# A change to a kernel

A Trainium2 kernel in Tile. Each change is traced through the code before it is run; then its result is given, and at the end why.

## The inputs

From the reference program:

~~~python
D_MODEL = 2048
BATCH = 1
SEQ = 512
DEPTH = 1
SGU_WIDTH = D_MODEL // 2
SGU_CHUNK = 128
SGU_GROUPS = 8
SGU_GROUP_DIM = SGU_WIDTH // SGU_GROUPS
HY_WIDTH = D_MODEL // 2
HY_ORDER = 2
HY_SHORT = 3
HY_EMB = 33
HY_BANDS = (HY_EMB - 1) // 2
HY_FILTER_HIDDEN = 64
HY_DIRS = 2
HY_DECAY_TARGET = 1e-2
HY_FAST_DECAY = 0.3
HY_SLOW_DECAY = 1.5
HY_FILTER_INIT_SCALE = 0.05
N_BRANCHES = 2
D_FF = 4 * D_MODEL
IN_WIDTH = 2 * SGU_WIDTH + (HY_ORDER + 1) * HY_WIDTH + N_BRANCHES * D_MODEL
N_MOD = 6
DEEPNORM_ALPHA = (2.0 * DEPTH) ** 0.25
DEEPNORM_BETA = (8.0 * DEPTH) ** -0.25
LN_EPS = 1e-5
kernel_name = "hybrid_gmlp_hyena_deepnorm_adaln_block"
~~~

The reference program's inputs, by name, type and shape:

~~~text
x: float32 [1, 512, 2048]
c: float32 [1, 2048]
w_ada: float32 [1, 2048, 12288]
b_ada: float32 [1, 12288]
w_in: float32 [1, 2048, 9216]
b_in: float32 [1, 9216]
sgu_ln_g: float32 [1, 1024]
sgu_ln_b: float32 [1, 1024]
sgu_w: float32 [1, 8, 128, 128]
sgu_b: float32 [1, 8, 128]
hy_conv_w: float32 [1, 3, 3072]
hy_conv_b: float32 [1, 3072]
hy_w1: float32 [1, 33, 64]
hy_b1: float32 [1, 64]
hy_w2: float32 [1, 64, 64]
hy_b2: float32 [1, 64]
hy_freq: float32 [1, 64]
hy_w3: float32 [1, 64, 4096]
hy_skip: float32 [1, 2, 1024]
w_branch_a: float32 [1, 1024, 2048]
w_branch_b: float32 [1, 1024, 2048]
w_o: float32 [1, 2048, 2048]
b_o: float32 [1, 2048]
ln1_g: float32 [1, 2048]
ln1_b: float32 [1, 2048]
w_m1: float32 [1, 2048, 8192]
b_m1: float32 [1, 8192]
w_m2: float32 [1, 8192, 2048]
b_m2: float32 [1, 2048]
ln2_g: float32 [1, 2048]
ln2_b: float32 [1, 2048]
~~~

## The kernel

This version passes the check below. Parts that the changes do not touch are left out, as marked.

~~~python
import math
from contextlib import ExitStack
import numpy as np
import concourse.bass as bass
import concourse.tile as tile
from concourse import mybir
from concourse._compat import with_exitstack
from concourse.masks import make_identity
F32 = mybir.dt.float32
F32R = mybir.dt.float32r
AF = mybir.ActivationFunctionType
OP = mybir.AluOpType
PSUM = bass.MemoryType.PSUM
DRAM = bass.MemoryType.DRAM
P = 128
D = 2048
L = 512
KC = D // P
W = 1024
FF = 8192
SLAB = 8
NSLAB = FF // (SLAB * P)
# ... lines 23 to 25 left out
ALPHA = 2.0 ** 0.25
N2 = 2 * L
TWO_PI = 2.0 * math.pi
C1 = 6.28125
C2 = float(np.float32(np.round((TWO_PI - C1) * 2.0 ** 21) / 2.0 ** 21))
C3 = float(np.float32(TWO_PI - C1 - C2))
MAGIC = 1.5 * 2.0 ** 23
@with_exitstack
def block_kernel(ctx: ExitStack, tc: tile.TileContext, t):
    nc = tc.nc
    const = ctx.enter_context(tc.tile_pool(name="const", bufs=1))
    heap = ctx.enter_context(tc.tile_pool(name="heap", bufs=39))
    actp = ctx.enter_context(tc.tile_pool(name="actp", bufs=KC))
    wts = ctx.enter_context(tc.tile_pool(name="wts", bufs=3))
    small = ctx.enter_context(tc.tile_pool(name="small", bufs=2))
    dram = ctx.enter_context(tc.tile_pool(name="dram", bufs=1, space=DRAM))
    psum = ctx.enter_context(tc.tile_pool(name="psum", bufs=8, space=PSUM))
    ALL = slice(0, L)
    HALVES = slice(0, L // 2), slice(L // 2, L)
    def slot(name, dt=F32):
        return heap.tile([P, 512], dt, name=name, tag="slot")
    def slot_pair(name):
        return slot(name + "h", F32R), slot(name + "l", F32R)
    def act_pair(kc):
        both = actp.tile([P, 1024], F32R, name=f"act{kc}", tag="act")
        return both[:, 0:512], both[:, 512:1024]
    def bank(name):
        return psum.tile([P, 512], F32, name=name, tag="bank")
    def f32(ap):
        return ap.bitcast(F32)
    def load(dst, src):
        nc.sync.dma_start(dst, src)
        return dst
    def split(src, hi, lo):
        nc.scalar.copy(hi, src)
        nc.vector.tensor_tensor(lo, src, f32(hi), op=OP.subtract)
    def blocks():
        w_in, w_o, w1, w2 = t["w_in"], t["w_o"], t["w_m1"], t["w_m2"]
        for kp in range(8):
            for cg in (4, 5):
                yield w_in, cg, kp
        def groups():
            for cg in (6, 7, 8, 9, 14):
                yield w_in, cg
            for cg in range(4):
                if cg < 3:
                    yield w_in, 15 + cg
                yield t["w_b"], cg
            for cg in (2, 3, 10, 0, 1):
                yield w_in, cg
            for cg in range(4):
                yield t["w_a"], cg
                if cg < 3:
                    yield w_in, 11 + cg
            for cg in (0, 1, 2, 3, 2, 3):
# ... lines 81 to 87 stand in the diff
        for w, cg in groups():
            for kp in range(w.shape[1]):
                yield w, cg, kp
    class Weights:
        def __init__(self):
            self.blocks = blocks()
            self.raw, self.ready, self.kept, self.used = [], [], {}, set()
            self.ahead, self.done = 1, False
        def load(self):
            w, cg, kp = next(self.blocks, (None, 0, 0))
            if w is None:
                self.done = True
                return
            raw = wts.tile([P, 1024], F32, name="wraw", tag="wraw")
            load(raw, w[cg, kp])
            self.raw.append((raw, (w.name, cg, kp)))
        def tiles(self, what):
            if what[0] == t["w_m2"].name and what[1] >= NSLAB * 4 - 2:
                both = [actp.tile([P, 1024], F32R, name="wkeep", tag="act") for _ in range(2)]
                self.kept[what] = both
                return both
            return [wts.tile([P, 1024], F32R, name=n, tag=n) for n in ("whi", "wlo")]
        def prepare(self):
            while self.raw and len(self.ready) <= self.ahead:
                raw, what = self.raw.pop(0)
                hi, lo = self.tiles(what)
                split(raw, hi, lo)
                self.ready.append((hi, lo, what))
                self.load()
        def take(self, w, cg, kp):
            if (w.name, cg, kp) in self.used:
                return self.kept[w.name, cg, kp]
            self.prepare()
            hi, lo, what = self.ready.pop(0)
            self.used.update(k for k in self.kept if k == what)
            assert what == (w.name, cg, kp), (what, w.name, cg, kp)
# ... lines 124 to 165 stand in the diff
                background.pop(0)()
            yield
    def dense(*args, **kw):
        out = []
        for _ in dense_steps(out, *args, **kw):
            pass
        return out
    def rstd_of(var):
        ve, sd, y, q, r = (small.tile(list(var.shape), F32, name=f"rs{k}", tag=f"rs{k}") for k in range(5))
        nc.vector.tensor_scalar(ve, var, 0.0, LN_EPS, op0=OP.max, op1=OP.add)
        nc.scalar.activation(sd, ve, AF.Sqrt)
        nc.vector.reciprocal(y, sd)
        nc.vector.tensor_mul(q, y, y)
        nc.vector.tensor_mul(q, q, ve)
        nc.vector.tensor_scalar(q, q, -0.5, 1.5, op0=OP.mult, op1=OP.add)
        nc.vector.tensor_mul(r, y, q)
        return r
    def cload(name, shape):
        return load(const.tile(list(shape), F32, name="c_" + name), t[name])
    hw1 = cload("hw1", (EMB, HID))
    featT = load(slot("featT")[:EMB], t["featT"])
    hcol = cload("hcol", (HID, 3))
    hw2 = cload("hw2", (HID, HID))
    bada = cload("bada", (P, 6, KC))
    cond = const.tile([P, D], F32, name="cond")
    for h in range(4):
        c_ = slice(512 * h, 512 * (h + 1))
        load(cond[:, c_], t["c"][:, c_].broadcast_to([P, 512]))
    ident = const.tile([P, P], F32, name="ident")
# ... lines 195 to 202 stand in the diff
        def __init__(self, order, room=lambda: 0):
            self.order, self.raw, self.room = [(m, kc, h) for m, kc in order for h in range(2)], [], room
        def load(self):
            early = sum(r[0] for r in self.raw)
            more = early < min(self.room(), 8)
            if self.order and (more or len(self.raw) - early < 3):
                m, kc, h = self.order.pop(0)
                if more:
                    raw = actp.tile([P, 1024], F32, name="araw", tag="act")
                else:
                    raw = wts.tile([P, 1024], F32, name="araw", tag="araw")
                load(raw, t["ada"][m, kc, h])
                self.raw.append((more, raw, m, kc, h))
        def step(self):
            _, raw, m, kc, h = self.raw.pop(0)
            nc.vector.scalar_tensor_tensor(raw, raw, 1.0, cond[:, 1024 * h:1024 * (h + 1)], op0=OP.mult,
                                           op1=OP.mult, accum_out=dots[:, m, kc, h:h + 1])
            if len(self.raw) < 8:
                self.load()
    def mod_sum(m, kc):
# ... lines 223 to 228 stand in the diff
        def __init__(self, w, x, hid, out):
            self.out = out[:HID]
            ps = bank("flt")
            nc.tensor.matmul(ps[:HID], w, x, start=True, stop=True)
            nc.scalar.activation(self.out, ps[:HID], AF.Identity, bias=hfb[:, hid:hid + 1], scale=hcol[:, 2:3])
        def finish(self):
            s, k = self.out, slot("sine_k")[:HID]
            nc.vector.tensor_scalar(k, s, 1.0 / TWO_PI, MAGIC, op0=OP.mult, op1=OP.add)
            nc.vector.tensor_scalar(k, k, -MAGIC, None, op0=OP.add)
            for c in (C1, C2, C3):
                nc.vector.scalar_tensor_tensor(s, k, -c, s, op0=OP.mult, op1=OP.add)
            nc.vector.tensor_scalar(s, s, math.pi, -math.pi, op0=OP.min, op1=OP.max)
            nc.scalar.activation(s, s, AF.Sin)
            return s
    def table(name, tiles):
        out = [load(slot(name), t[name][i]) for i in range(tiles)]
        def columns(k):
            return out[k // 4][:, k % 4 * P:(k % 4 + 1) * P]
        return columns
    class Forward:
        def __init__(self, src, cs):
            self.src, self.cs = src, cs
        def minus(self, out, a, b):
            if self.cs:
                nc.vector.scalar_tensor_tensor(out, a, -1.0, b, op0=OP.mult, op1=OP.add)
            else:
                nc.vector.tensor_tensor(out, a, b, op=OP.subtract)
        def even(self):
            ee = bank("f_ee")
            nc.tensor.matmul(ee, fc(4 * self.cs), self.src[0], start=True, stop=True)
            self.e0, self.ea = slot("bf_e0"), slot("bf_ea")
            nc.scalar.copy(self.e0, ee)
            self.eo = bank("f_eo")
            nc.tensor.matmul(self.eo, fc(4 * self.cs + 1), self.src[2], start=True, stop=True)
        def odd(self):
            self.o = []
            for cols in ((2, 3), (6, 8)) if self.cs == 0 else ((6, 7), (2, 9)):
                o = bank("f_o")
                for i, k in enumerate(cols):
                    nc.tensor.matmul(o, fc(k), self.src[2 * i + 1], start=(i == 0), stop=(i == 1))
                self.o.append(o)
        def sums(self, tiles):
            nc.vector.tensor_tensor(self.ea, self.e0, self.eo, op=OP.add)
            self.minus(self.e0, self.e0, self.eo)
            for half, e in enumerate((self.ea, self.e0)):
                o = self.o[half]
                nc.vector.tensor_tensor(tiles[half], e, o, op=OP.add)
                self.minus(tiles[2 + half], e, o)
    PARTS = [(o, hf, cs) for o, hf in ((1, 1), (1, 0), (0, 0), (0, 1)) for cs in range(2)]
    class Filters:
        def __init__(self):
            self.one = Sine(hw1, featT, 0, slot("sine"))
            self.a2 = slot("sine")
            nc.gpsimd.memset(self.a2[HID:], 0.0)
            nc.gpsimd.memset(self.a2[HID:HID + 1, 0:1], 1.0)
            self.src, self.raw, self.stores, self.kept, self.win = [], [], [], {}, []
        def middle(self):
            self.two = Sine(hw2, self.one.finish(), 1, self.a2)
        def ready(self):
            self.two.finish()
            self.a2 = self.a2.rearrange("h (p k) -> h k p", k=4)
        def fetch(self, n):
            o, hf, cs = PARTS[n]
            if cs == 0:
                w = [slot("w3") for _ in range(2)]
                for d in range(2):
                    load(w[d][:HID], t["w3"][o, hf, d])
                both = slot("w3p")
                load(both[HID:HID + 1], t["skip"][o, hf:hf + 1])
                self.raw.append((w, both))
            if n in (0, 2):
                for i in (2, 3) if hf else (0, 1):
                    self.win.append(load(actp.tile([P, 1024], F32, name="win", tag="act"), t["win"][i]))
        def mixed(self, n):
            if n % 2 == 0:
                self.w, self.sum = self.raw.pop(0)
                wf, wb = (w[:HID] for w in self.w)
                nc.gpsimd.tensor_tensor(self.sum[:HID], wf, wb, op=OP.add)
                nc.gpsimd.tensor_tensor(wf, wf, wb, op=OP.subtract)
        def taps(self, n):
            hf, cs = PARTS[n][1:]
            k, w = (HID, self.w[0]) if cs else (HID + 1, self.sum)
            src = []
# ... lines 312 to 338 left out
    def first_input(kc, xt):
        mod_sum(slice(0, 2), kc)
        hi, lo = act_pair(kc)
        sc, sh = mod[:, 1, kc:kc + 1], mod[:, 0, kc:kc + 1]
        nc.scalar.activation(hi, xt, AF.Identity, bias=sh, scale=sc)
        nc.scalar.activation(xt, xt, AF.Identity, bias=sh, scale=sc)
        nc.gpsimd.tensor_tensor(lo, xt, f32(hi), op=OP.subtract)
# ... lines 346 to 362 left out
    for s_, c_ in zip(silu, quarters):
        nc.scalar.activation(s_, c_, AF.Sigmoid)
    ada = Modulation(((m, kc) for kc in range(KC) for m in range(2)), lambda: KC - 2 - len(h1) - (4 if flt.win else 0))
    for _ in range(3):
# ... lines 367 to 369 left out
    for s_, c_ in zip(silu, quarters):
        nc.vector.tensor_tensor(c_, c_, s_, op=OP.mult)
# ... lines 372 to 380 left out
        for _ in range(4):
# ... lines 382 to 385 left out
    for _ in range(5):
# ... lines 387 to 390 left out
    for n in range(8):
# ... lines 392 to 399 left out
        sums = flt.transform(n)
# ... lines 401 to 411 left out
    weights.ahead = 2
# ... lines 413 to 415 left out
    for kp in range(8):
# ... lines 417 to 433 left out
        ps = bank("tr")
# ... lines 435 to 439 left out
    class Conv:
        def __init__(self, o, hf):
            self.o, self.hf, self.u, self.c, self.s, self.k = o, hf, [], [], [], []
# ... lines 443 to 465 left out
        def times(self, i):
            ck, sk = self.k[i]
            c_, s_, x = self.c[i], self.s[i], slot("prod")
# ... lines 469 to 474 left out
        def fold(self, part):
            def both(a, b):
# ... lines 477 to 496 left out
        ps = bank("inv")
        for cs in range(2):
            nc.tensor.matmul(ps, ic(4 * cs + COLUMN[cl]), y[cl][cs], start=(cs == 0), stop=(cs == 1))
        nc.vector.tensor_tensor(gate, ps, gate, op=OP.mult)
# ... lines 501 to 504 left out
        ps = bank("inv2")
# ... lines 506 to 514 left out
    def do(f, *args):
        return lambda: f(*args)
# ... lines 517 to 523 left out
    def between(conv):
# ... lines 525 to 532 left out
    def merged(*parts):
        out = {}
        for p_ in parts:
            for k, v in p_.items():
                out.setdefault(k, []).extend(v)
        return out
# ... lines 539 to 542 left out
    def last(conv):
# ... lines 544 to 552 left out
    def gate(branch, cg, stages=None):
        ps = dense(t["w_in"], 10 + 4 * branch + cg, 8, h1, stages=stages)
# ... lines 555 to 562 left out
    for _ in range(3):
# ... lines 564 to 566 left out
    for cg in range(4):
# ... lines 568 to 570 left out
        ps = dense(t["w_b"], cg, 4, Bp)
        for i in range(4):
            nc.vector.tensor_tensor(sg[i], sg[i], ps[i], op=OP.mult)
            mix.append(sg[i])
    zv = [[None, None] for _ in range(4)]
    mv = const.tile([P, 4, 2], F32, name="mv")
    st = const.tile([P, 4, 2, 6], F32, name="st")
    for hf in range(2):
        bb = load(slot("bvb"), t["b_v"][hf:hf + 1].broadcast_to([P, 512]))
        ps = dense(t["w_in"], 2 + hf, 8, h1, by_token=True)
        for i in range(4):
            zv[i][hf] = slot(f"zv{i}{hf}")
            nc.vector.tensor_tensor(zv[i][hf], ps[i], bb, op=OP.add)
        for i in range(4):
            nc.scalar.activation(zv[i][hf], zv[i][hf], AF.Gelu)
        for i in range(4):
            nc.vector.bn_stats(st[:, i, hf], zv[i][hf])
    def normed():
        for i in range(4):
            nc.vector.bn_aggr(mv[:, i], st[:, i])
        return rstd_of(mv[:, :, 1])
    def norm_rows(hf):
        return [load(slot("sln"), t[n][hf:hf + 1].broadcast_to([P, 512])) for n in ("sgu_g", "sgu_lb")]
    def norm(hf, i):
        (lg, lb), z = ln_rows[hf], zv[i][hf]
        nc.vector.tensor_scalar(z, z, mv[:, i, 0:1], rv[:, i:i + 1], op0=OP.subtract, op1=OP.mult)
        nc.vector.tensor_tensor(z, z, lg, op=OP.mult)
        nc.vector.tensor_tensor(z, z, lb, op=OP.add)
    def rows(hf):
        sgu_rows[hf] = load(slot("sw"), t["sgu_w"][hf]), load(slot("sb"), t["sgu_b"][hf:hf + 1].broadcast_to([P, 512]))
    def spatial(hf, k, out):
        sw, sb = sgu_rows[hf]
        s = slice(k * P, (k + 1) * P)
        ps = bank("mix")
        for i in range(4):
            nc.tensor.matmul(ps[:, i * P:(i + 1) * P], zv[i][hf][:, s], sw[:, s], start=True, stop=True)
        m_ = slot("mixed")
        nc.vector.tensor_tensor(m_.rearrange("c (n q) -> c n q", n=4), ps.rearrange("c (n q) -> c n q", n=4),
                                sb[:, None, s].to_broadcast([P, 4, P]), op=OP.add)
        out.append(m_)
    Ap = []
    mixed = [], []
    sgu_rows = [None, None]
    rv = normed()
    ln_rows = [norm_rows(hf) for hf in range(2)]
    stages = {1 + i: [do(norm, 0, i)] for i in range(4)}
    stages.update({5: [do(norm, 1, 0)], 6: [do(norm, 1, 1), do(rows, 0)], 7: [do(norm, 1, 2), do(norm, 1, 3)]})
    sg = gate(0, 0, stages)
    for hf in range(2):
        stages = {k: [do(spatial, k // 3, i, mixed[k // 3]) for i in (2 * (k % 3) - 2, 2 * (k % 3) - 1)]
                  for k in (1, 2, 4, 5)} if hf == 0 else {}
        if hf == 0:
            stages[3] = [do(rows, 1)]
        ps = dense(t["w_in"], hf, 8, h1, stages=stages)
        for i in range(4):
            u, n = slot("u"), 4 * hf + i
            nc.scalar.activation(u, ps[i], AF.Gelu, bias=bin_c[:, n:n + 1], scale=1.0)
            nc.vector.tensor_tensor(mixed[hf][i], mixed[hf][i], u, op=OP.mult)
        for u in mixed[hf]:
            Ap.append(slot_pair("A"))
            split(u, *Ap[-1])
    mp = []
    def parts(kc):
        hi, lo = act_pair(kc)
        split(mix[kc], hi, lo)
        mp.append((hi, lo))
    for cg in range(4):
        if cg:
            sg = gate(0, cg)
        ps = dense(t["w_a"], cg, 4, Ap,
                   stages={k: [do(parts, 3 * k + j) for j in range(3)] for k in range(4)} if cg == 3 else None)
        for i in range(4):
            m_ = mix[4 * cg + i]
            nc.vector.tensor_tensor(sg[i], sg[i], ps[i], op=OP.mult)
            nc.vector.tensor_tensor(m_, m_, sg[i], op=OP.add)
    assert not background
    for m in (2, 4, 3, 5):
# ... lines 648 to 828 stand in the diff
        f = []
        if s:
# ... lines 831 to 868 stand in the diff
        return math.pi * (((2 * k[None, :] + 1) * (4 * p + cl)[:, None]) % (2 * N2)) / N2
    cols = [fn(angles(cl)) for fn in (np.cos, np.sin) for cl in (0, 2, 1, 3)]
    fwd = np.zeros((3, 128, 512), np.float32)
    inv = np.zeros((2, 128, 512), np.float32)
    for i, m in enumerate(cols + [-cols[7], -cols[3]]):
        fwd[i // 4, :, i % 4 * 128:(i % 4 + 1) * 128] = m
        if i < 8:
            inv[i // 4, :, i % 4 * 128:(i % 4 + 1) * 128] = m.T / L
    return fwd, inv
def _features():
    f = np.float32
    tt = np.linspace(0.0, 1.0, L).astype(f)[:, None]
    omega = f(2.0 * math.pi) * np.arange(L, dtype=f)[:, None] / f(L)
    bands = np.linspace(1e-4, (EMB - 1) // 2 - 1, (EMB - 1) // 2).astype(f)[None, :]
    arg = (bands * omega).astype(f)
    feats = np.concatenate([tt, np.cos(arg), -np.sin(arg)], axis=-1).astype(f)
    lo, hi = math.log(1e-2) / 1.5, math.log(1e-2) / 0.3
    deltas = np.abs(np.linspace(lo, hi, W)).astype(f)[None, :]
    win = np.exp((-tt * deltas).astype(f)).astype(f)
    return np.ascontiguousarray(feats.T), win
def _blocks(w, pairs_last=True):
    k, n = w.shape
    a = w.reshape(k // 256, 2, 128, n // 512, 512).transpose(3, 0, 2, 1, 4)
    return np.ascontiguousarray(a).reshape(n // 512, k // 256, 128, 1024)
def _layout(x, c, w_ada, b_ada, w_in, b_in, sgu_ln_g, sgu_ln_b, sgu_w, sgu_b,
            hy_conv_w, hy_conv_b, hy_w1, hy_b1, hy_w2, hy_b2, hy_freq, hy_w3, hy_skip,
            w_branch_a, w_branch_b, w_o, b_o, ln1_g, ln1_b,
            w_m1, b_m1, w_m2, b_m2, ln2_g, ln2_b):
    con = np.ascontiguousarray
    col = lambda v: con(v.reshape(-1, 128).T)
    feats, win = _features()
    fwd, inv = _transforms()
    a = {}
    a["c"] = con(c)
    a["featT"], a["fwd"], a["inv"] = feats, fwd, inv
    a["win"] = con(win.reshape(128, 2, 2, 2, 512).transpose(3, 1, 0, 2, 4)).reshape(4, 128, 1024)
    a["hw1"], a["hw2"] = con(hy_w1[0]), con(hy_w2[0])
    a["hcol"] = con(np.stack([hy_b1[0], hy_b2[0], hy_freq[0]], axis=1))
    a["w3"] = con(hy_w3[0].reshape(HID, 2, 2, 2, 512).transpose(2, 3, 1, 0, 4))
    a["skip"] = con(hy_skip[0].reshape(2, 2, 512))
    a["xT"] = con(x[0].T).reshape(KC, 128, L)
    a["ada"] = con(w_ada[0].T.reshape(6, KC, 128, 2, 1024).transpose(0, 1, 3, 2, 4))
    a["bada"] = con(b_ada[0].reshape(6, KC, 128).transpose(2, 0, 1))
    a["w_in"] = _blocks(w_in[0])
    a["bin"] = col(b_in[0])
    a["b_v"] = con(b_in[0][W:2 * W]).reshape(2, 512)
    cw = np.concatenate([hy_conv_w[0], hy_conv_b[0][None]], axis=0)
    a["hcw"] = con(cw.reshape(4, 24, 128).transpose(2, 1, 0))
    a["sgu_g"], a["sgu_lb"] = con(sgu_ln_g[0]).reshape(2, 512), con(sgu_ln_b[0]).reshape(2, 512)
# ... lines 918 to 925 stand in the diff
    return a
def kernel(**inputs):
    import concourse.bacc as _bacc
    from concourse.bass_utils import run_bass_kernel_spmd as _run
    arrays = _layout(**{k: np.asarray(v) for k, v in inputs.items()})
    nc = _bacc.Bacc("TRN2", target_bir_lowering=False, num_devices=1)
    t, feed = {}, {}
# ... lines 933 to 941 stand in the diff
~~~

## The check

Each version is built for the chip and then run in the instruction-level simulator with its race detector on. The run must end, and the outputs must be finite and agree with the reference within bounds. A version can fail by a data race, a semaphore race, a deadlock, NaN or inf, wrong values, a read of memory that it has not written, or a refusal by the build. The simulator fills memory that was never written with NaN and refuses most reads of bytes that still belong to an earlier tile. Tile gives a tile its slot at its first write; tiles of one tag take their slots in the order in which the code first writes them, while other ready work may be reordered; a deadlock over slots is found when the kernel is built.

## Change 1, to the kernel above

~~~diff
--- before.py
+++ after.py
@@ -81,7 +81,7 @@
                 yield w_o, cg
             for s in range(NSLAB):
                 n = SLAB // 4
-                for cg in range(n) if s else (0, 1, 0, 1):
+                for cg in range(n) if s else (0, 0, 1):
                     yield w1, s * n + cg
                 for cg in (0, 1, 2, 3):
                     yield w2, s * 4 + cg
@@ -124,42 +124,26 @@
             return hi, lo
     weights = Weights()
     background = []
-    def dense_steps(out, w, cg, pairs, act, tok=ALL, by_token=False, stages=None, tail=None):
+    def dense_steps(out, w, cg, pairs, act, tok=ALL, by_token=False, stages=None):
         n = tok.stop - tok.start
         full = [bank(f"d{i}") for i in range(4)]
         out.extend(b[:, :n] for b in full)
-        def products(i, kp, hi, lo):
+        for kp in range(pairs):
+            hi, lo = weights.take(w, cg, kp)
             for j in range(2):
                 kc = 2 * kp + j
                 ah, al = act[kc]
                 first, last = kc == 0, kc == 2 * pairs - 1
-                if by_token:
-                    s = slice(i * P, (i + 1) * P)
-                    c = slice(512 * j, 512 * (j + 1))
-                    terms = (ah[:, s], hi[:, c]), (ah[:, s], lo[:, c]), (al[:, s], hi[:, c])
-                else:
-                    s = slice(512 * j + i * P, 512 * j + (i + 1) * P)
-                    terms = (hi[:, s], ah[:, tok]), (hi[:, s], al[:, tok]), (lo[:, s], ah[:, tok])
-                for m, (a, b) in enumerate(terms):
-                    nc.tensor.matmul(out[i], a, b, start=first and m == 0, stop=last and m == 2)
-                if not tail or kp < pairs - 2:
-                    yield
-        kept = []
-        for kp in range(pairs):
-            hi, lo = weights.take(w, cg, kp)
-            if tail and kp >= pairs - 2:
-                kept.append((kp, hi, lo))
-                if len(kept) == 2:
-                    for i in range(4):
-                        for k_ in kept:
-                            for _ in products(i, *k_):
-                                pass
-                        tail(i, out[i])
-            else:
-                live = [products(i, kp, hi, lo) for i in range(4)]
-                for _ in range(2):
-                    for g in live:
-                        next(g)
+                for i in range(4):
+                    if by_token:
+                        s = slice(i * P, (i + 1) * P)
+                        c = slice(512 * j, 512 * (j + 1))
+                        terms = (ah[:, s], hi[:, c]), (ah[:, s], lo[:, c]), (al[:, s], hi[:, c])
+                    else:
+                        s = slice(512 * j + i * P, 512 * j + (i + 1) * P)
+                        terms = (hi[:, s], ah[:, tok]), (hi[:, s], al[:, tok]), (lo[:, s], ah[:, tok])
+                    for m, (a, b) in enumerate(terms):
+                        nc.tensor.matmul(out[i], a, b, start=first and m == 0, stop=last and m == 2)
             for f in (stages or {}).get(kp, ()):
                 f()
             if background:
@@ -195,8 +179,6 @@
     make_identity(nc, ident)
     inv_d = const.tile([P, 1], F32, name="inv_d")
     nc.vector.memset(inv_d, 1.0 / D)
-    mean4 = const.tile([P, P], F32, name="mean4")
-    nc.vector.memset(mean4, 1.0 / 512.0)
     dots = const.tile([P, 6, KC, 2], F32, name="dots")
     mod = const.tile([P, 6, KC], F32, name="mod")
     class Modulation:
@@ -223,6 +205,7 @@
         nc.vector.tensor_tensor(mod[:, m, kc], dots[:, m, kc, 0], dots[:, m, kc, 1], op=OP.add)
         nc.vector.tensor_tensor(mod[:, m, kc], mod[:, m, kc], bada[:, m, kc], op=OP.add)
     spec = dram.tile([2, 2, 4, 2, P, 512], F32, name="spec")
+    grow = dram.tile([2, D], F32, name="grow")
     hfb = const.tile([HID, 2], F32, name="hfb")
     nc.vector.tensor_scalar(hfb, hcol[:, 0:2], hcol[:, 2:3], None, op0=OP.mult)
     class Sine:
@@ -648,181 +631,154 @@
         mod_sum(m, slice(0, KC))
     for kc in range(12, KC):
         parts(kc)
-    class Norm:
-        def __init__(self):
-            self.s, self.s2, self.shift = slot("ln_s"), slot("ln_s2"), slot("ln_k")
-            self.rs, self.mr = slot("ln_r"), slot("ln_m")
-            self.rest = []
-        def first(self, chunks):
-            tot = slot("ln_t")
-            nc.vector.tensor_tensor(tot, chunks[0], chunks[1], op=OP.add)
-            for c_ in chunks[2:]:
-                nc.vector.tensor_tensor(tot, tot, c_, op=OP.add)
-            ps = bank("ln_shift")
-            nc.tensor.matmul(ps, mean4, tot, start=True, stop=True)
-            nc.scalar.copy(self.shift, ps)
-        def shifted(self, c_, eng=nc.vector):
-            eng.tensor_tensor(c_, c_, self.shift, op=OP.subtract)
-        def add(self, chunks, fresh=False, tok=ALL):
-            s, s2 = self.s[:, tok], self.s2[:, tok]
-            sq = []
-            for c_ in chunks:
-                sq.append(s2 if fresh and not sq else slot("ln_sq")[:, tok])
-                nc.scalar.activation(sq[-1], c_, AF.Square)
-            for i, c_ in enumerate(chunks):
-                if fresh and i == 0:
-                    nc.gpsimd.tensor_copy(s, c_)
-                else:
-                    nc.gpsimd.tensor_tensor(s, s, c_, op=OP.add)
-                    nc.vector.tensor_tensor(s2, s2, sq[i], op=OP.add)
-        def add_one(self, c_, tok):
-            sq = slot("ln_sq")[:, tok]
-            nc.scalar.activation(sq, c_, AF.Square)
-            nc.gpsimd.tensor_tensor(self.s[:, tok], self.s[:, tok], c_, op=OP.add)
-            self.catch_up(tok)
-            self.rest.append(sq)
-        def catch_up(self, tok):
-            for sq in self.rest:
-                nc.vector.tensor_tensor(self.s2[:, tok], self.s2[:, tok], sq, op=OP.add)
-            self.rest = []
-        def sums(self, tok):
-            ps = bank("ln_ps")
-            for k, acc in enumerate((self.s, self.s2)):
-                for i in range(2):
-                    c0 = tok.start + i * P
-                    nc.tensor.matmul(ps[:, 2 * k + i:2 * k + i + 1], acc[:, c0:c0 + P], inv_d, start=True, stop=True)
-            v, m = (small.tile([P, 2], F32, name=f"ln_{k}", tag=f"ln_{k}") for k in "vm")
-            nc.vector.tensor_copy(m, ps[:, 0:2])
-            nc.vector.tensor_mul(v, m, m)
-            nc.vector.tensor_tensor(v, ps[:, 2:4], v, op=OP.subtract)
-            r = rstd_of(v)
-            nc.vector.scalar_tensor_tensor(m, m, -1.0, r, op0=OP.mult, op1=OP.mult)
-            self.cols = r, m
-        def spread(self, tok):
-            ps = bank("ln_b")
-            for k, src in enumerate(self.cols):
-                for i in range(2):
-                    c0 = (2 * k + i) * P
-                    nc.tensor.matmul(ps[:, c0:c0 + P], src[:, i:i + 1].to_broadcast([P, P]), ident,
-                                     start=True, stop=True)
-            nc.scalar.copy(self.rs[:, tok], ps[:, 0:256])
-            nc.scalar.copy(self.mr[:, tok], ps[:, 256:512])
-        def scale(self, x, tok):
-            nc.vector.tensor_tensor(x, x, self.rs[:, tok], op=OP.mult)
-        def move(self, x, tok, eng):
-            eng.tensor_tensor(x, x, self.mr[:, tok], op=OP.add)
     warm = small.tile([P, 1], F32, name="warm", tag="warm")
     nc.scalar.activation(warm, inv_d, AF.Sqrt)
-    cols = cload("cols", (P, 6, KC))
+    cols = cload("cols", (P, 2, KC))
     bm1 = cload("bm1", (P, FF // P))
-    b_o, ln1_g, ln1_b, b_m2, ln2_g, ln2_b = (cols[:, i] for i in range(6))
-    lnc = const.tile([P, 5, KC], F32, name="lnc")
-    gbo, a2, s2, ag, ab = (lnc[:, i] for i in range(5))
-    g1, sc2, sh2, g2 = mod[:, 2], mod[:, 4], mod[:, 3], mod[:, 5]
-    nc.vector.tensor_mul(gbo, g1, b_o)
+    ln1_g, ln1_b = (cols[:, i] for i in range(2))
+    lnc = const.tile([P, 2, KC], F32, name="lnc")
+    a2, s2 = (lnc[:, i] for i in range(2))
+    sc2, sh2 = mod[:, 4], mod[:, 3]
     nc.vector.tensor_mul(a2, ln1_g, sc2)
     nc.vector.tensor_mul(s2, ln1_b, sc2)
     nc.vector.tensor_tensor(s2, s2, sh2, op=OP.add)
-    nc.vector.tensor_scalar(ag, ln1_g, ALPHA, None, op0=OP.mult)
-    nc.vector.tensor_mul(ab, g2, b_m2)
-    nc.vector.scalar_tensor_tensor(ab, ln1_b, ALPHA, ab, op0=OP.mult, op1=OP.add)
-    r1 = []
-    ln1 = Norm()
-    def residual_load(cg):
-        r1.extend(load(slot("xr"), t["xT"][n]) for n in range(4 * cg, 4 * cg + 4))
-    def residual(n):
-        nc.scalar.activation(r1[n], r1[n], AF.Identity, bias=gbo[:, n:n + 1], scale=ALPHA)
-    def gated(ps, gate_, n, tok):
-        x = r1[n][:, tok]
-        nc.vector.scalar_tensor_tensor(x, ps, gate_[:, n:n + 1], x, op0=OP.mult, op1=OP.add)
-        return x
-    def add_to(ln, ps, gate_, cg, count, tok=ALL):
-        xs = [gated(ps[i], gate_, 4 * cg + i, tok) for i in range(4)]
-        if count:
-            ln.add(xs, tok=tok)
-    def add_late(ln, gate_, cg, tok):
-        def late(i, ps):
-            ln.add_one(gated(ps, gate_, 4 * cg + i, tok), tok)
-            if i == 3:
-                ln.catch_up(tok)
-        return late
-    def first_group(ln):
-        ln.first(r1[:4])
-        for x in r1[:4]:
-            ln.shifted(x)
-        ln.add(r1[:4], True)
+    TILES = range(4)
+    COLS = [slice(512 * c, 512 * (c + 1)) for c in range(4)]
+    def gate_rows():
+        both = small.tile([P, 2, KC], F32, name="gcols", tag="gcols")
+        nc.scalar.copy(both[:, 0], mod[:, 2])
+        nc.scalar.copy(both[:, 1], mod[:, 5])
+        ps = bank("gT")
+        nc.tensor.transpose(ps[:2 * KC, :P], both.rearrange("p g k -> p (g k)"), ident)
+        rows_ = slot("gT")
+        nc.scalar.copy(rows_[:2 * KC, :P], ps[:2 * KC, :P])
+        for i in range(2):
+            nc.sync.dma_start(grow[i].rearrange("(k p) -> k p", p=P), rows_[i * KC:(i + 1) * KC, :P])
+    def row(src, name="row"):
+        return load(slot(name), src.broadcast_to([P, 512]))
+    gate_rows()
+    g1_row = [wts.tile([P, 1024], F32, name="g1row", tag="araw") for _ in range(2)]
+    for i, g in enumerate(g1_row):
+        load(g, grow[0:1, 1024 * i:1024 * (i + 1)].broadcast_to([P, 1024]))
+    load(cond, grow[1:2].broadcast_to([P, D]))
+    g1_row = [g1_row[c // 2][:, c % 2 * 512:(c % 2 + 1) * 512] for c in range(4)]
+    g2_row = [cond[:, s] for s in COLS]
+    r = [[None] * 4 for _ in TILES]
+    st1 = const.tile([P, 4, 4, 6], F32, name="st1")
+    st2 = const.tile([P, 4, 4, 6], F32, name="st2")
+    def residual(c):
+        gb = row(t["rows"][0:1, COLS[c]])
+        nc.gpsimd.tensor_scalar(gb, gb, 1.0 / ALPHA, None, op0=OP.mult)
+        nc.gpsimd.tensor_tensor(gb, gb, g1_row[c], op=OP.mult)
+        for i in TILES:
+            r[i][c] = load(slot("r"), t["x"][i][:, COLS[c]])
+            nc.gpsimd.tensor_tensor(r[i][c], r[i][c], gb, op=OP.add)
+    def token_dense(w, cg, pairs, act, tiles=TILES, stages=None):
+        out = {i: bank("t") for i in tiles}
+        for kp in range(pairs):
+            hi, lo = weights.take(w, cg, kp)
+            for j in range(2):
+                kc = 2 * kp + j
+                ah, al = act[kc]
+                c = slice(512 * j, 512 * (j + 1))
+                for i in tiles:
+                    s = slice(i * P, (i + 1) * P)
+                    for m, (a, b) in enumerate(((ah[:, s], hi[:, c]), (ah[:, s], lo[:, c]), (al[:, s], hi[:, c]))):
+                        nc.tensor.matmul(out[i], a, b, start=kc == 0 and m == 0, stop=kc == 2 * pairs - 1 and m == 2)
+            for f in (stages or {}).get(kp, ()):
+                f()
+        return out
+    def gated_1(ps, c, tiles=TILES):
+        for i in tiles:
+            x = slot("gated")
+            nc.vector.tensor_tensor(x, ps[i], g1_row[c], op=OP.mult)
+            nc.vector.scalar_tensor_tensor(r[i][c], r[i][c], ALPHA, x, op0=OP.mult, op1=OP.add)
+            nc.vector.bn_stats(st1[:, i, c], r[i][c])
+    def gated_2(ps, c, tiles=TILES, stats=False):
+        for i in tiles:
+            x = slot("gated")
+            nc.vector.tensor_tensor(x, ps[i], g2_row[c], op=OP.mult)
+            nc.vector.tensor_tensor(r[i][c], r[i][c], x, op=OP.add)
+            if stats:
+                nc.vector.bn_stats(st2[:, i, c], r[i][c])
+    def moments(st, tiles):
+        m = small.tile([P, len(tiles), 2], F32, name="moments", tag="moments")
+        for k, i in enumerate(tiles):
+            nc.vector.bn_aggr(m[:, k], st[:, i])
+        return m[:, :, 0], rstd_of(m[:, :, 1])
     h2 = []
-    def normal_1(k, tok):
-        ln1.scale(r1[k][:, tok], tok)
-        ln1.move(r1[k][:, tok], tok, nc.gpsimd)
-    def second_input(k, tok, between=None):
-        if k == len(h2):
-            h2.append(act_pair(k))
-        x = r1[k][:, tok]
-        hi, lo = (h[:, tok] for h in h2[k])
-        h = slot("h2")[:, tok]
-        nc.gpsimd.tensor_scalar(h, x, a2[:, k:k + 1], s2[:, k:k + 1], op0=OP.mult, op1=OP.add)
-        nc.scalar.activation(hi, x, AF.Identity, bias=s2[:, k:k + 1], scale=a2[:, k:k + 1])
-        if between is not None:
-            normal_1(between, tok)
-        nc.vector.tensor_tensor(lo, h, f32(hi), op=OP.subtract)
-    def normal_both(k, tok):
-        if k < 2:
-            normal_1(k, tok)
-        else:
-            second_input(k - 2, tok, k if k < KC else None)
-    def spread_over(step, tok, first, k0=0, k1=KC, n=2):
-        return {first + i // n: [do(step, k0 + j, tok) for j in range(i, min(i + n, k1 - k0))]
-                for i in range(0, min(k1 - k0, n * (8 - first)), n)}
-    def prepare(cg, k):
-        return {k: [do(residual, 4 * cg + i) for i in range(4)],
-                k + 1: [do(ln1.shifted, r1[4 * cg + i]) for i in range(4)] if cg else []}
+    def normal_1(mom, tiles, c):
+        for k, i in enumerate(tiles):
+            nc.vector.tensor_scalar(r[i][c], r[i][c], mom[0][0][:, k:k + 1], mom[0][1][:, k:k + 1],
+                                    op0=OP.subtract, op1=OP.mult)
+    def second_input(tiles, kc):
+        ps = bank("h2T")
+        for k in range(2):
+            for j, i in enumerate(tiles):
+                s = slice((kc + k) % 4 * P, ((kc + k) % 4 + 1) * P)
+                nc.tensor.transpose(ps[:, (2 * k + j) * P:(2 * k + j + 1) * P], r[i][kc // 4][:, s], ident)
+        tok = slice(tiles[0] * P, (tiles[-1] + 1) * P)
+        h = slot("h2")
+        for k in range(2):
+            if kc + k == len(h2):
+                h2.append(act_pair(kc + k))
+            hi = h2[kc + k][0][:, tok]
+            x, hx = ps[:, 256 * k:256 * (k + 1)], h[:, 256 * k:256 * (k + 1)]
+            nc.scalar.activation(hi, x, AF.Identity, bias=s2[:, kc + k:kc + k + 1], scale=a2[:, kc + k:kc + k + 1])
+            nc.vector.tensor_scalar(hx, x, a2[:, kc + k:kc + k + 1], s2[:, kc + k:kc + k + 1], op0=OP.mult, op1=OP.add)
+        for k in range(2):
+            hi, lo = (x[:, tok] for x in h2[kc + k])
+            nc.vector.tensor_tensor(lo, h[:, 256 * k:256 * (k + 1)], f32(hi), op=OP.subtract)
+    def skip_path(c):
+        g, b, m = (row(t["rows"][k:k + 1, COLS[c]]) for k in (1, 2, 3))
+        nc.gpsimd.tensor_tensor(m, m, g2_row[c], op=OP.mult)
+        nc.vector.scalar_tensor_tensor(b, b, ALPHA, m, op0=OP.mult, op1=OP.add)
+        for i in TILES:
+            nc.vector.scalar_tensor_tensor(r[i][c], r[i][c], ALPHA, g, op0=OP.mult, op1=OP.mult)
+            nc.vector.tensor_tensor(r[i][c], r[i][c], b, op=OP.add)
     w_o = t["w_o"]
-    residual_load(0)
-    add_to(ln1, dense(w_o, 0, 8, mp, stages=merged(prepare(0, 4), {5: [do(residual_load, 1)]})), g1, 0, False)
-    add_to(ln1, dense(w_o, 1, 8, mp, stages=merged(
-        {1: [do(first_group, ln1)]}, prepare(1, 2), {5: [do(residual_load, 2)]})), g1, 1, True)
+    early, late = (0, 1), (2, 3)
     tok_0, tok_1 = HALVES
-    for tok in HALVES:
-        for cg in (2, 3):
+    mom = {early: [], late: []}
+    def norm_stages(tiles, first):
+        out = {first: [lambda: mom[tiles].append(moments(st1, tiles)), do(normal_1, mom[tiles], tiles, 0)]}
+        for k in range(1, 4):
+            out.setdefault(first + k, []).append(do(normal_1, mom[tiles], tiles, k))
+        return out
+    residual(0)
+    gated_1(token_dense(w_o, 0, 8, mp, stages={2: [do(residual, 1)]}), 0)
+    gated_1(token_dense(w_o, 1, 8, mp, stages={2: [do(residual, 2)], 5: [do(residual, 3)]}), 1)
+    for tiles in (early, late):
+        for c in (2, 3):
             stages = {}
-            if tok is tok_0:
-                stages = prepare(cg, 2)
-                if cg == 2:
-                    stages[5] = [do(residual_load, 3)]
-            elif cg == 2:
-                stages = merged({1: [do(ln1.sums, tok_0)], 2: [do(ln1.spread, tok_0)]},
-                                spread_over(normal_1, tok_0, 3, n=4))
-            else:
-                stages = spread_over(second_input, tok_0, 1)
-            add_to(ln1, dense(w_o, cg, 8, mp, tok, stages=stages), g1, cg, True, tok)
+            if tiles is late:
+                stages = norm_stages(early, 1) if c == 2 else {}
+                ks = range(0, 6, 2) if c == 2 else range(6, KC, 2)
+                for n, kc in enumerate(ks):
+                    stages.setdefault(5 + n if c == 2 else 1 + n, []).append(do(second_input, early, kc))
+            gated_1(token_dense(w_o, c, 8, mp, tiles, stages), c, tiles)
     def hidden(ps, n0, f, tok=ALL):
         for i in range(4):
             n = n0 + i
             if len(f) <= i + n0 % SLAB:
                 f.append(slot_pair("f"))
             fh, fl = (x[:, tok] for x in f[i + n0 % SLAB])
-            r = slot("relu")[:, tok]
-            nc.scalar.activation(r, ps[i], AF.Relu, bias=bm1[:, n:n + 1], scale=1.0)
-            nc.scalar.activation(fh, r, AF.Square)
-            nc.vector.tensor_tensor(r, r, r, op=OP.mult)
-            nc.vector.tensor_tensor(fl, r, f32(fh), op=OP.subtract)
-    def skip_path(k, _):
-        nc.gpsimd.tensor_scalar(r1[k], r1[k], ag[:, k:k + 1], ab[:, k:k + 1], op0=OP.mult, op1=OP.add)
-    pairs = []
-    def normal_2(k, tok):
-        if k < KC:
-            ln2.scale(r1[k][:, tok], tok)
-        if 0 <= k - 1 < KC:
-            ln2.move(r1[k - 1][:, tok], tok, nc.vector if k % 3 == 0 else nc.gpsimd)
-        if k >= 2:
-            n = k - 2
-            if n % 2 == 0:
-                pairs.append(slot("out").rearrange("p (k t) -> p k t", k=2))
-            x = r1[n][:, tok]
-            nc.scalar.activation(pairs[-1][:, n % 2], x, AF.Identity, bias=ln2_b[:, n:n + 1], scale=ln2_g[:, n:n + 1])
-            if n % 2:
-                nc.sync.dma_start(t["out"][n // 2][:, :, tok], pairs[-1])
+            x = slot("relu")[:, tok]
+            nc.scalar.activation(x, ps[i], AF.Relu, bias=bm1[:, n:n + 1], scale=1.0)
+            nc.scalar.activation(fh, x, AF.Square)
+            nc.vector.tensor_tensor(x, x, x, op=OP.mult)
+            nc.vector.tensor_tensor(fl, x, f32(fh), op=OP.subtract)
+    def last_norm(i, spread):
+        mean, rstd = moments(st2, (i,))
+        shift = small.tile([P, 1], F32, name="shift", tag="shift")
+        nc.vector.scalar_tensor_tensor(shift, mean, -1.0, rstd, op0=OP.mult, op1=OP.mult)
+        for c in range(4):
+            x = r[i][c]
+            nc.scalar.activation(x, x, AF.Identity, bias=shift, scale=rstd)
+            nc.vector.tensor_tensor(x, x, ln2_g[c], op=OP.mult)
+            eng = nc.gpsimd if c in spread else nc.vector
+            eng.tensor_tensor(x, x, ln2_b[c], op=OP.add)
+            nc.sync.dma_start(t["out"][i][:, COLS[c]], x)
     w1, w2 = t["w_m1"], t["w_m2"]
     n1 = SLAB // 4
     for s in range(NSLAB):
@@ -831,38 +787,28 @@
             for cg in range(n1):
                 hidden(dense(w1, s * n1 + cg, 8, h2), SLAB * s + 4 * cg, f)
         else:
-            plans = [merged({0: [do(second_input, k, tok_0) for k in (14, 15)], 1: [do(ln1.sums, tok_1)],
-                             2: [do(ln1.spread, tok_1)]}, spread_over(normal_both, tok_1, 3, 0, 5, 1)),
-                     spread_over(normal_both, tok_1, 0, 5, 13, 1),
-                     spread_over(normal_both, tok_1, 0, 13, KC + 2, 1), spread_over(skip_path, None, 0)]
-            for i, stages in enumerate(plans):
-                hidden(dense(w1, i % 2, 8, h2, HALVES[i // 2], stages=stages), 4 * (i % 2), f, HALVES[i // 2])
+            stages = norm_stages(late, 0)
+            for n, kc in enumerate(range(0, KC, 2)):
+                stages.setdefault(3 + n // 2, []).append(do(second_input, late, kc))
+            hidden(dense(w1, 0, 8, h2, tok_0, stages=stages), 0, f, tok_0)
+            hidden(dense(w1, 0, 8, h2, tok_1), 0, f, tok_1)
+            hidden(dense(w1, 1, 8, h2, stages={2 * c: [do(skip_path, c)] for c in range(4)}), 4, f)
         if s < NSLAB - 1:
             for cg in range(4):
-                add_to(None, dense(w2, 4 * s + cg, SLAB // 2, f), g2, cg, False)
+                gated_2(token_dense(w2, 4 * s + cg, SLAB // 2, f), cg)
             continue
-        ln2 = Norm()
-        def part(cg, tok=ALL, stages=None):
-            if cg < 3 or tok is early:
-                add_to(ln2, dense(w2, 4 * s + cg, SLAB // 2, f, tok, stages=stages), g2, cg, cg > 0, tok)
-            else:
-                dense(w2, 4 * s + 3, SLAB // 2, f, tok, stages=stages, tail=add_late(ln2, g2, 3, tok))
-        def shift(cg, eng=nc.vector):
-            return [do(ln2.shifted, r1[n], eng) for n in range(4 * cg, 4 * cg + 4)]
-        def norm_early(a, b):
-            return [do(normal_2, k, early) for k in range(a, b)]
-        early, late = HALVES
-        part(0)
-        part(1, stages={1: [do(first_group, ln2)], 2: shift(1), 3: shift(2, nc.gpsimd)})
-        part(2, early, {0: shift(3, nc.gpsimd)})
-        part(3, early)
-        part(2, late, {0: [do(ln2.sums, early)], 1: [do(ln2.spread, early)] + norm_early(0, 3),
-                       2: norm_early(3, 7), 3: norm_early(7, 10)})
-        part(3, late, {0: norm_early(10, 14), 1: norm_early(14, KC + 2)})
-        ln2.sums(late)
-        ln2.spread(late)
-        for k in range(KC + 2):
-            normal_2(k, late)
+        gated_2(token_dense(w2, 4 * s, SLAB // 2, f), 0, stats=True)
+        ln2_g = [row(t["rows"][4:5, COLS[c]], "ln2") for c in range(4)]
+        ln2_b = [wts.tile([P, 1024], F32, name="ln2b", tag="araw") for _ in range(2)]
+        for i, g in enumerate(ln2_b):
+            load(g, t["rows"][5:6, 1024 * i:1024 * (i + 1)].broadcast_to([P, 1024]))
+        ln2_b = [ln2_b[c // 2][:, c % 2 * 512:(c % 2 + 1) * 512] for c in range(4)]
+        weights.ahead = 9
+        gated_2(token_dense(w2, 4 * s + 1, SLAB // 2, f), 1, stats=True)
+        for i in TILES:
+            for c in (2, 3):
+                gated_2(token_dense(w2, 4 * s + c, SLAB // 2, f, (i,)), c, (i,), stats=True)
+            last_norm(i, (0, 2) if i < 3 else (1,))
 def _transforms():
     k, p = np.arange(128), np.arange(128)
     def angles(cl):
@@ -918,8 +864,9 @@
     a["sgu_w"] = con(sgu_w[0].reshape(2, 4, 128, 128).transpose(0, 3, 1, 2)).reshape(2, 128, 512)
     a["sgu_b"] = con(sgu_b[0]).reshape(2, 512)
     a["w_a"], a["w_b"], a["w_o"] = _blocks(w_branch_a[0]), _blocks(w_branch_b[0]), _blocks(w_o[0])
-    vecs = np.stack([b_o[0], ln1_g[0], ln1_b[0], b_m2[0], ln2_g[0], ln2_b[0]])
-    a["cols"] = con(vecs.reshape(6, KC, 128).transpose(2, 0, 1))
+    a["cols"] = con(np.stack([ln1_g[0], ln1_b[0]]).reshape(2, KC, 128).transpose(2, 0, 1))
+    a["rows"] = con(np.stack([b_o[0], ln1_g[0], ln1_b[0], b_m2[0], ln2_g[0], ln2_b[0]]))
+    a["x"] = con(x[0]).reshape(4, 128, D)
     a["w_m1"], a["bm1"] = _blocks(w_m1[0]), col(b_m1[0])
     m2 = w_m2[0].reshape(NSLAB, SLAB // 2, 2, 128, 4, 512).transpose(0, 4, 1, 3, 2, 5)
     a["w_m2"] = con(m2).reshape(NSLAB * 4, SLAB // 2, 128, 1024)
@@ -933,9 +880,9 @@
     for name, a in arrays.items():
         feed[f"in_{name}"] = a
         t[name] = nc.dram_tensor(f"in_{name}", a.shape, mybir.dt.from_np(a.dtype), kind="ExternalInput").ap()
-    t["out"] = nc.dram_tensor("out_0", (KC // 2, 128, 2, L), F32, kind="ExternalOutput").ap()
+    t["out"] = nc.dram_tensor("out_0", (4, 128, D), F32, kind="ExternalOutput").ap()
     with tile.TileContext(nc) as tc:
         with tc.manual_schedule():
             block_kernel(tc, t)
     r = _run(nc, [feed], core_ids=[0])
-    return np.ascontiguousarray(np.asarray(r.results[0]["out_0"]).transpose(0, 2, 1, 3).reshape(D, L).T)[None]
+    return np.ascontiguousarray(np.asarray(r.results[0]["out_0"]).reshape(L, D))[None]
~~~

### Trace

1. Hunks, in order.
 - `blocks()`: the first w1 slab yields groups `(0, 0, 1)` instead of `(0, 1, 0, 1)`.
 - `dense_steps`: `tail` and the interleaved generator go; the matmul loop becomes plain.
 - `mean4` goes; DRAM tile `grow` comes.
 - `Norm` is replaced by token-major residuals `r[i][c]` (16 heap slots), `st1`/`st2`, `token_dense` (banks "t"), `second_input` (banks "h2T", tag "act"), `skip_path` and `last_norm`.
 - In the MLP, slab 0 is re-planned and the last slab sets `weights.ahead = 9`.
 - Host: new `rows` and `x`, `cols` cut to 2, output (4,128,D).

2. Does the weight order match its takers? w_o is produced as 0,1,2,3,2,3 and taken as 0, 1, early 2,3, late 2,3. Slab 0 takes w1 group 0 (tok_0), 0 (tok_1), 1, which matches `(0, 0, 1)`. In the last slab, groups 30 and 31 come from `ready` for i=0 and from `kept` for i=1..3. The assert in `take` holds.

3. Arithmetic. `gb = b_o/ALPHA*g1`, then `r = (x+gb)*ALPHA + ps*g1`, which is alpha·x + g1·(ps+b_o). `skip_path` gives ALPHA·r·ln1_g + ALPHA·ln1_b + b_m2·g2. `last_norm` uses shift = -mean·rstd. The output reshapes to (L, D). Values agree.

4. `gate_rows`: `both` [P,32] is transposed to ps[:32,:128]. Rows 0-15 go to grow[0] and 16-31 to grow[1], written before the broadcast loads. `cond` is rewritten after the modulation has finished (`assert not background`). The "araw" tag holds two g1 tiles in three slots, and two ln2_b tiles later, after the last `gated_1`. Tile tracks these tiles, so each read follows its write.

5. Operands. `second_input` reads PSUM on ScalarE and VectorE; GpSimd gets SBUF only (`gb`, `g1_row`, `m`, `g2_row`, `r`, `ln2_b`). `gated_1` has one PSUM input. Four transposes share an h2T bank in disjoint columns and none accumulates, so clearing has_written does no harm. Legal.

6. Heap slots: r 16 + f 16 = 32 of 39, plus three `skip_path` rows or four ln2_g, plus a relu or gated tile. It fits. SBUF growth is a few hundred bytes at most, against removed `mean4` (512 B) and smaller `cols`/`lnc`.

7. `weights.ahead = 9`: at the take of cg1 kp0, `ready` holds kp0 and kp1, and `prepare` also splits kp2, kp3 and six kept blocks. The kp3 split wants the whi slot of kp0, whose matmuls come later in the code. Does that close a cycle? Those matmuls need only kp0's tiles, already split, and banks freed by the earlier `hidden`. ScalarE waits on PE, and PE does not wait on anything behind that split on ScalarE. The 16 kept act tiles need h2 free; its last reader is the w1 dense before. No cycle.

8. The "act" tag around w_o: `actp` has `bufs=KC`, 16. `mp` holds 16 act tiles, every one read by every w_o group, up to late c=3. `h2.append(act_pair(kc + k))` wants new act tiles. In late c=2, `stages.setdefault(5 + n ...)` runs `second_input(early, 0)` at kp 5, kc 2 at kp 6 and kc 4 at kp 7. At that point all 16 act slots belong to `mp`, and mp[0] is last read by late c=3 kp 0.
 So `nc.scalar.activation(hi, x, ...)` for h2[0] cannot get a slot until PE has run w_o group 3 (late), kp 0.

9. What does that matmul need? With `ahead` at 2, each take leaves two blocks ready. At late c=2 kp 5, `ready` is 5, 6, 7 before the pop. Block (w_o, 3, 0) is split in the take at kp 6, after the kp 5 stage. Its `nc.scalar.copy(hi, src)` therefore stands behind the h2[0] activation on ScalarE in code order. The Trainium skill states that the ScalarE queue is strict FIFO. In code order: the activation waits for mp[0]'s release, the release for the PE matmul of group 3 kp 0, that matmul for the split's copy, and the copy for the activation. That is a cycle.
 VectorE repeats it: `lo` of h2 waits for `hi`, and the split's subtract follows it.

10. Could reordering break it? If the scheduler moves the ready split copy ahead of the unplaced activation, the cycle opens. Banks would then suffice: two c=2, three h2T and two c=3, seven of eight. The kernel is traced under `tc.manual_schedule()`, and nothing printed shows whether that keeps each engine in code order; its name and the hand interleaving point that way.
 The removed code ran `spread_over(second_input, tok_0, 1)` only in group 3, with chunks k and k+1 at stage 1+k/2, just after mp[k], mp[k+1] had their last reads, and left 14 and 15 to the following dense. That plan never asked for a slot released by later code; the new plan does, by three chunk pairs. In c=3 at kp 1 it wants eight h2 tiles when four mp tiles are done.

11. Remaining: `norm_stages(late, 0)` puts all four `normal_1` calls at or before kp 3, ahead of the first late transposes there. Late halves of h2 are written while the early halves are read; the column ranges are disjoint. `moments` tiles have two buffers and short lives. These close.

12. Weighing. The values, operands and weight order hold. The one serious fault is the act-slot cycle in late w_o c=2, kp 5: a certain deadlock if engine order follows the code, none if the split copies are hoisted. The likelier forecast is a deadlock found when the kernel is built, with passing as the alternative.

Verdict before the run: it deadlocks (chance of passing: 40 in 100).

### Result

The version deadlocked.

~~~text
DeadlockException: Deadlock detected!
Tile act0_8955 (needed by I-8956, InstActivation from kernel.py::727) is waiting for a slot of tag 'act' of pool 'actp' (bufs=16); all of that tag's slots are held by act0_7744, act10_7864, act11_7867, act12_7886, act13_7889, act14_7892, act15_7895, act1_7747, act2_7750, act3_7783, act4_7786, act5_7789, act6_7822, act7_7825, act8_7828, act9_7861.
Tile wraw_8967 (needed by I-8968, InstDMACopy from kernel.py::57) is waiting for a slot of tag 'wraw' (without tag= or offset=, a tile's tag is its name) of pool 'wts' (bufs=3); all of that tag's slots are held by wraw_8895, wraw_8915, wraw_8935.
If the tiles on a line above must be live at the same time, raise bufs= for their tag or give some of them another tag.
  line 884, in kernel: with tile.TileContext(nc) as tc:
~~~

## Trying a fix

Steps 8 and 9 found it: `act0_8955` is the first tile of `h2`, and the sixteen `act` holders are `mp`. `wraw_8967` is secondary, its three holders being blocks whose splits are stuck. A repair must ask for each `h2` pair only after late `c == 3` has read that `mp` pair.

~~~diff
--- before.py
+++ after.py
@@ -754,7 +754,6 @@
             if tiles is late:
                 stages = norm_stages(early, 1) if c == 2 else {}
-                ks = range(0, 6, 2) if c == 2 else range(6, KC, 2)
-                for n, kc in enumerate(ks):
-                    stages.setdefault(5 + n if c == 2 else 1 + n, []).append(do(second_input, early, kc))
+                for kc in range(0, KC, 2) if c == 3 else ():
+                    stages.setdefault(kc // 2, []).append(do(second_input, early, kc))
             gated_1(token_dense(w_o, c, 8, mp, tiles, stages), c, tiles)
     def hidden(ps, n0, f, tok=ALL):
~~~

Stage n of late `c == 3` follows the last reads of `mp[2n]` and `mp[2n + 1]`, so 2n + 2 slots are free for 2n + 2 `h2` tiles, and all sixteen exist before the first w1 dense. Two accumulating banks leave six for `h2T`. The remaining risk is a fault the deadlock hid, chiefly `weights.ahead = 9`, where the kp3 split waits on later kp0 matmuls; those need nothing behind that split, so a pass is likelier. Chance of passing: 77 in 100.

The patched version passed the check.

The run confirms that asking for each `h2` pair after the matching `mp` reads removes the cycle; it was a run of the check, not on a chip. `weights.ahead = 9` stayed in and also passed. The patch cures the fault. It gives up the overlap of three early pairs with late group 2, their transposes included, though those need no "act" slot. The "must" in the try is stricter than the fault requires: a pair may be asked for before its `mp` reads if the splits that those reads need stand ahead of the request. The pairs that the change had in group 3 met this. At kp k such a request waited for reads at kp k + 2, and the take at kp k had already split that block. The patch therefore holds those pairs back two stages without need.

## Why change 1 failed

The rule, from the message and the code: where each engine keeps its code order, as here under `tc.manual_schedule()`, a slot request must not stand, on one engine, before work that the slot's release needs. The kernel before the change kept to it by calling `second_input` only from late group 3, stage 1 on. By stage 1+n, 2n+4 chunks of `mp` had been finished and 2n+2 tiles were wanted, so each request followed its release in code order.

On a chip. The build stops while the instructions are being ordered, so no program exists and nothing reaches a chip.

The trace in hindsight. The forecast cause is the reported one; steps 8 and 9 decided it and hold. Step 10's doubt, whether the split might be hoisted past the activation, rested on an unprinted property of `manual_schedule`; the exception settles that it was not. Step 10's count at kp 1 of group 3, eight tiles wanted with four chunks done, is right, but that request closes no cycle of its own: block kp 3 is split in the take at kp 1, ahead of it.

Step 7's finding that `weights.ahead = 9` closes no cycle could not be tested by the failing build. The patched version keeps that line and passed, which bears the finding out.

To carry over. When a change moves the first write of a tile in a full tag earlier, find the last reader of the tile whose slot it takes. Then check that nothing this reader needs, such as a weight split, stands behind the new write on the same engine, or behind work that waits for that write on another engine.
